# A change to a kernel

A Trainium2 kernel in raw Bass. Each change is traced through the code before it is run; then its result is given, and at the end why.

## The inputs

From the reference program:

~~~python
D_MODEL = 2048
BATCH = 1
SEQ = 256
DEPTH = 1
CTX_LEN = 256
GRID_W = 64
GLA_HEADS = 4
GLA_V_WIDTH = D_MODEL // 2
GLA_K_WIDTH = GLA_V_WIDTH // 2
GLA_HEAD_K = GLA_K_WIDTH // GLA_HEADS
GLA_HEAD_V = GLA_V_WIDTH // GLA_HEADS
GLA_GATE_RANK = 16
GLA_GATE_TEMP = 16.0
GLA_CHUNK = 64
HY_WIDTH = D_MODEL // 2
HY_EMB_DIM = 33
HY_FILTER_HIDDEN = 64
HY_N_INNER = 2
HY_FAST_DECAY = 0.3
HY_SLOW_DECAY = 1.5
HY_DECAY_TARGET = 1e-2
FFN_HIDDEN = ((8 * D_MODEL // 3 + 255) // 256) * 256
NORM_EPS = 1e-6
IN_SIZES = (GLA_K_WIDTH, GLA_K_WIDTH, GLA_V_WIDTH, GLA_GATE_RANK, GLA_GATE_RANK,
            GLA_V_WIDTH, 3 * HY_WIDTH, 2 * D_MODEL)
IN_WIDTH = sum(IN_SIZES)
IN_OFFSETS = tuple(sum(IN_SIZES[:i + 1]) for i in range(len(IN_SIZES) - 1))
CTX_COL_START = IN_SIZES[0]
CTX_COL_END = sum(IN_SIZES[:5])
kernel_name = "hybrid_gla_hyena_dit_layer"
~~~

The reference program's inputs, by name, type and shape:

~~~text
x: float32 [1, 256, 2048]
c: float32 [1, 2048]
ctx: float32 [1, 256, 2048]
c_ctx: float32 [2048]
w_ada: float32 [1, 2048, 12288]
b_ada: float32 [1, 12288]
norm_pre_mix: float32 [1, 2048]
norm_post_mix: float32 [1, 2048]
norm_pre_ffn: float32 [1, 2048]
norm_post_ffn: float32 [1, 2048]
w_in: float32 [1, 2048, 10272]
gla_wg_f: float32 [1, 16, 512]
gla_bg_f: float32 [1, 512]
gla_wg_b: float32 [1, 16, 512]
gla_bg_b: float32 [1, 512]
gla_norm: float32 [1, 256]
hy_short_w: float32 [1, 3, 3072]
hy_short_b: float32 [1, 3072]
hy_emb_w: float32 [1, 33, 64]
hy_emb_b: float32 [1, 64]
hy_mlp_w: float32 [1, 2, 64, 64]
hy_mlp_b: float32 [1, 2, 64]
hy_freq: float32 [1, 3, 64]
hy_out_w: float32 [1, 64, 2048]
hy_skip: float32 [1, 1024]
p_gla: float32 [1, 1024, 2048]
p_hy: float32 [1, 1024, 2048]
w_out: float32 [1, 2048, 2048]
ffn_gate: float32 [1, 2048, 5632]
ffn_up: float32 [1, 2048, 5632]
ffn_down: float32 [1, 5632, 2048]
~~~

## The kernel

This version passes the check below. Parts that the changes do not touch are left out, as marked.

~~~python
import math
from contextlib import ExitStack
import numpy as np
import concourse.bass as bass
from concourse import mybir
D, SEQ, CTX = 2048, 256, 256
HEADS, DK, DV, RANK = 4, 128, 256, 16
KW_, VW_ = HEADS * DK, HEADS * DV
CHUNK, TEMP = 64, 16.0
HY, EMB, HID = 1024, 33, 64
FFN = 5632
EPS = 1e-6
P = 128
KD = D // P
C_Q, C_K, C_V, C_LR = 0, KW_, 2 * KW_, 2 * KW_ + VW_
C_G = C_LR + 2 * RANK
C_ZH = C_G + VW_
C_MG = C_ZH + 3 * HY
K_ID, K_ONE, K_TRI, K_TRC, K_REL, K_FWD = 0, 128, 256, 640, 896, 1408
K_END = K_FWD + 1024
def layer(nc, x, c, ctxt, c_ctx, w_ada, b_ada, n_pre_mix, n_post_mix, n_pre_ffn, n_post_ffn, w_in,
          wg_f, bg_f, wg_b, bg_b, gla_norm, sh_w, sh_b, emb_w, emb_b, mlp_w, mlp_b, freq, out_w,
# ... lines 23 to 25 left out
    ALU, ACT = mybir.AluOpType, mybir.ActivationFunctionType
    MUL, ADD, SUB = ALU.mult, ALU.add, ALU.subtract
    es = ExitStack()
    with es:
        def sem(name):
            return es.enter_context(nc.semaphore(name))
        KB = 1024
        O_RAW, O_HI, O_LO, O_A2, O_ACC, O_GB = 0, 16 * KB, 32 * KB, 48 * KB, 56 * KB, 64 * KB
        O_HX, O_RC, O_M, O_C = 72 * KB, 104 * KB, 136 * KB, 192 * KB
        O_COL = O_C + K_END * 4
        O_EVC = O_COL + 1728
        ARENA = O_EVC + 2048
        es.enter_context(nc.sbuf_tensor("arena", [P, ARENA], u8))
        BASE = nc.sbuf_base - ARENA
        def at(name, off, shape, dt=f32):
            return nc.alloc_sbuf_tensor_at(name, shape, dt, offset=BASE + off)
# ... lines 42 to 46 left out
        grow = at("grow", O_GB, [P, D])
# ... lines 48 to 113 left out
        hx2 = at("hx2", O_HX, [P, KD, 512], f32r)
        hf = at("hf", O_M, [P, FFN // P, SEQ])
        ft = at("ft", O_M + 44 * KB, [P, 4, 512])
        hs = at("hs", O_RC + 16 * KB, [P, 4, 512], f32r)
        yo = at("yo", O_HX, [P, 2, D])
        junk2 = at("junk2", O_M, [P, 2, D])
        cp = at("cp", O_C, [P, K_END])
        col1 = at("col1", O_COL, [P, P])
        col2 = at("col2", O_COL + 512, [P, 112])
        modc = at("modc", O_COL + 960, [P, 6, KD])
        cs = at("cs", O_COL + 1344, [P, 2, KD])
        st = at("st", O_COL + 1472, [P, 40])
        pick = st[:, 36:39]
        eps = at("eps", O_COL + 1632, [P, 1])
        ident = cp[:, K_ID:K_ID + P]
        ones = cp[:, K_ONE:K_ONE + P]
# ... lines 130 to 135 left out
        G_NORM, SH_W, SH_B, SKIP, L_B, L_F = 0, 2, 74, 98, 106, 109
        ps = es.enter_context(nc.psum_tensor("ps", [P, 4096], f32))
        def bank(b, n=1):
            return ps[:, 512 * b:512 * (b + n)]
        def halves(b, part):
            return bank(b, 2).rearrange("p (t h n) -> p t h n", t=2, h=2)[:, :, part, :]
        kk_dram = nc.dram_tensor("kk_dram", [P, 4 * HY], f32, kind="Internal").ap()
        s_const = sem("s_const")
        s_vec = sem("s_vec")
        s_zero = sem("s_zero")
        s_pick = sem("s_pick")
        s_toks = sem("s_toks")
        s_win = sem("s_win")
        ada_in = [sem(f"ada_in{i}") for i in range(4)]
        ada_mm, ada_sum = sem("ada_mm"), sem("ada_sum")
        s_id, s_vec1 = sem("s_id"), sem("s_vec1")
        t_sem = {e: sem(f"start_{e}") for e in "pda"}
        m_pe, m_act, m_dve = sem("m_pe"), sem("m_act"), sem("m_dve")
        w_in_s = [sem(f"w_in{i}") for i in range(4)]
        hi_done, lo_done, mm_done = sem("hi_done"), sem("lo_done"), sem("mm_done")
        ev_act, ev_dve, gate_done = sem("ev_act"), sem("ev_dve"), sem("gate_done")
        x_sem = {e: sem(f"step_{e}") for e in "pda"}
        a2_in = [sem(f"a2_in{i}") for i in range(2)]
        a2_done = sem("a2_done")
        s_wgz, s_kks, s_kkl, s_inv = sem("s_wgz"), sem("s_kks"), sem("s_kkl"), sem("s_inv")
        s_row = [sem(f"s_row{i}") for i in range(4)]
        s_x1 = sem("s_x1")
        j_act, j_dve, j_pe = sem("j_act"), sem("j_dve"), sem("j_pe")
        j_sum, j_xn, w_sq = sem("j_sum"), sem("j_xn"), sem("w_sq")
        n_pe, n_act, n_dve = sem("n_pe"), sem("n_act"), sem("n_dve")
        f_act, f_add, f_up = sem("f_act"), sem("f_add"), sem("f_up")
        f_silu, f_dve = sem("f_silu"), sem("f_dve")
        hs_hi, hs_lo = sem("hs_hi"), sem("hs_lo")
        e_act, e_dve = sem("e_act"), sem("e_dve")
        y_done = sem("y_done")
        y_sq, y_row = sem("y_sq"), sem("y_row")
        s_out = sem("s_out")
        c_act, c_dve, c_pe = sem("c_act"), sem("c_dve"), sem("c_pe")
        GROUPS = ([("lr", 0, 4), ("kv", 0, 8), ("kv", 1, 8), ("kv", 2, 8)]
                  + [("q", i, 4) for i in range(2)] + [("g", i, 4) for i in range(4)]
                  + [("zh", i, 4) for i in (4, 5, 6, 7, 8, 9, 10, 11, 0, 1, 2, 3)]
                  + [("mg", i, 4) for i in range(16)] + [("p", i, 4) for i in range(8)]
                  + [("w", i, 16) for i in range(2)])
        UNITS = [(n, kind, i, q, q == cnt - 1) for n, (kind, i, cnt) in enumerate(GROUPS)
                 for q in range(cnt)]
        NM = len(UNITS)
        NG = FFN // 256
        NF = 8 * NG
        LAG = 3
        N_GRP = {kind: [n for n, gr in enumerate(GROUPS) if gr[0] == kind] for kind, _, _ in GROUPS}
        def last_unit(n):
            return sum(cnt for _, _, cnt in GROUPS[:n + 1]) - 1
        def banks_of(n):
            kind, i, _ = GROUPS[n]
            if kind == "lr":
                return 4
            if kind in ("kv", "p", "w"):
                return 4 * (i % 2)
            return 4 + 2 * (n % 2)
        STEPS = [("red", 0, 32, "pd"), ("decay", 1, 34, "pad"), ("ctxw", 0, 36, "pad"),
                 ("ctxs", 0, 38, "pa"), ("decay", 0, 41, "pad"), ("kstate", 0, 43, "pad"),
                 ("kturn", 0, 45, "pad")]
        for h in range(HEADS):
            STEPS += [("cum", h, 47 + 8 * h, "pad"), ("score", h, 50 + 8 * h, "pd"),
                      ("mix", h, 53 + 8 * h, "pa")]
        STEPS += [("sumsq", 0, 80, "pda"), ("onorm", 0, 82, "d"), ("onorm", 1, 84, "d"),
                  ("onorm", 2, 86, "d"), ("onorm", 3, 88, "d"), ("uturn", 0, 91, "pa"),
                  ("red", 1, 93, "pd")]
        STEPS += [("dft", i, 97 + 5 * i, "pd") for i in range(4)]
        STEPS += [("idft", 0, 118, "pd"), ("idft", 1, 122, "pd"), ("cut", 0, 128, "d"),
                  ("cut", 1, 134, "d"), ("red", 2, 153, "pd"), ("row", 0, 158, "d")]
        PLACE = {(0, 0): 0, (0, 2): 1, (1, 1): 2, (1, 2): 3, (0, 1): 4, (1, 0): 5}
        def stepno(name, i=0):
            return next(n for n, s in enumerate(STEPS) if s[:2] == (name, i))
        def steps_at(u):
            return [n for n, s in enumerate(STEPS) if s[2] == u]
        def upto(table, engine, n):
            return sum(engine in s[3] for s in table[:n + 1])
        def enter_step(eng, me, table, sems, n):
            order = table[n][3]
            k = order.index(me)
            for e in (order[:k] if k else "pda"):
                v = upto(table, e, n if k else n - 1)
                if v and (k or e != me):
                    eng.wait_ge(sems[e], v)
# ... lines 221 to 223 left out
        def a2_at(u):
            return [a for a, v in enumerate(A2_AT) if v == u]
        START = [("turn", 0, -9, "pda"), ("turn", 1, 3, "pd")]
        START += [("sine", i, 4 + 2 * i, "pda") for i in range(3)]
        START += [("filt", i, 10 + 2 * i, "pd") for i in range(2)]
        START += [("square", 0, 12, "a"), ("rows", 0, 15, "pa"), ("norm", 0, 17, "d"),
                  ("spec", 0, 18, "pa"), ("cols", 0, 21, "pd"), ("spec", 1, 22, "pa"),
                  ("rows", 1, 31, "pa"), ("cols", 1, 32, "pd")]
        def startno(name, i=0):
            return next(n for n, s in enumerate(START) if s[:2] == (name, i))
        EARLY = {0: (5, 8), 1: (9, 12)}
        def start_at(u):
            return [n for n, s in enumerate(START) if s[2] == u]
        N_ADA = 32
        ADA_PE = 1280
        def ada_done(eng, n):
            eng.wait_ge(ada_sum, 2 * n + 2)
            eng.wait_ge(ada_mm, n + 1)
        block = es.enter_context(nc.Block())
        def unit_source(u):
            n, kind, i, q, last = UNITS[u]
            w3 = w_in.rearrange("(k p) n -> p k n", p=P)
            if kind == "lr":
                return w3[:, 4 * q:4 * q + 4, C_LR:C_LR + P], 4
            if kind == "kv":
                return w3[:, 2 * q:2 * q + 2, C_K + 512 * i:C_K + 512 * (i + 1)], 2
            if kind in ("q", "g", "zh", "mg"):
                c0 = {"q": C_Q, "g": C_G, "zh": C_ZH, "mg": C_MG}[kind] + 256 * i
                return w3[:, 4 * q:4 * q + 4, c0:c0 + 256], 4
            if kind == "p":
                w = (p_gla if q < 2 else p_hy).rearrange("(k p) n -> p k n", p=P)
                return w[:, 4 * (q % 2):4 * (q % 2) + 4, 256 * i:256 * (i + 1)], 4
            return w_out.rearrange("(k p) n -> p k n", p=P)[:, q:q + 1, 1024 * i:1024 * (i + 1)], 1
        @block.sync
        def _(sp):
# ... lines 259 to 279 left out
            for uu in range(NM):
                if uu >= 4:
                    sp.wait_ge(hi_done, uu - 3)
                    sp.wait_ge(lo_done, uu - 3)
                srcw, kt_n = unit_source(uu)
                width = srcw.shape[1] * srcw.shape[2]
# ... lines 286 to 298 left out
            with sp.Fori(0, NG // 2) as it:
                for j in range(16):
                    w3 = (gate3, up3)[j // 4 % 2]
                    sp.wait_ge(hi_done, it * 16 + (NM + j - 3))
                    sp.wait_ge(lo_done, it * 16 + (NM + j - 3))
                    sp.dma_start(raw[:, j % 4, :].rearrange("p (k n) -> p k n", k=4),
                                 w3[:, 4 * (j % 4):4 * (j % 4) + 4,
                                    bass.ds(it * 512 + 256 * (j // 8), 256)]
                                 ).then_inc(w_in_s[j % 4], 16)
            with sp.Fori(0, FFN // P // 4) as it:
                for j in range(8):
                    sp.wait_ge(hi_done, it * 8 + (NM + NF + j - 3))
                    sp.wait_ge(lo_done, it * 8 + (NM + NF + j - 3))
                    sp.dma_start(raw[:, j % 4, :],
                                 w_down[bass.ds(it * 512 + P * (j // 2), P),
                                        1024 * (j % 2):1024 * (j % 2) + 1024]
                                 ).then_inc(w_in_s[j % 4], 16)
            for t in range(2):
                for hh in range(2):
                    sp.wait_ge(e_dve, 1 + 2 * t + hh)
                    sp.dma_start(out[P * t:P * (t + 1), 1024 * hh:1024 * (hh + 1)],
                                 yo[:, t, 1024 * hh:1024 * (hh + 1)]).then_inc(s_out, 16)
            sp.wait_ge(s_out, 64)
        @block.gpsimd
        def _(pool):
            pool.dma_start(outw[:], out_w).then_inc(s_win, 16)
            pool.dma_start(win[:], k_win.rearrange("(t p) n -> p t n", p=P)).then_inc(s_win, 16)
            pool.wait_ge(s_zero, 3)
            for dst, srcw in ((wgz[0:RANK, 0:KW_], wg_f), (wgz[RANK:2 * RANK, KW_:2 * KW_], wg_b),
                              (wgz[32:33, 0:KW_], bg_f), (wgz[32:33, KW_:2 * KW_], bg_b)):
                pool.dma_start(dst, srcw).then_inc(s_wgz, 16)
            pool.wait_ge(t_sem["a"], upto(START, "a", startno("spec", 1)))
            pool.dma_start(kk_dram, kk[:].rearrange("p a b n -> p (a b n)")).then_inc(s_kks, 16)
            for e in "pda":
                pool.wait_ge(x_sem[e], upto(STEPS, e, stepno("onorm", 3)))
            pool.wait_ge(s_kks, 16)
            pool.dma_start(kk2[:].rearrange("p a b n -> p (a b n)"), kk_dram).then_inc(s_kkl, 16)
            pool.dma_start(inv[:], k_inv.rearrange("k p n -> p k n")).then_inc(s_inv, 16)
            pool.wait_ge(x_sem["d"], upto(STEPS, "d", stepno("dft", 3)))
            pool.dma_start(grow[:], b_ada[:, 2 * D:3 * D].broadcast_to([P, D])).then_inc(s_row[0], 16)
            pool.wait_ge(x_sem["p"], upto(STEPS, "p", stepno("red", 2)))
            pool.dma_start(acc[:], n_post_mix.broadcast_to([P, D])).then_inc(s_row[1], 16)
            pool.wait_ge(ev_dve, N_GRP["w"][0])
            pool.dma_start(x1[:], x.rearrange("(t p) n -> p t n", p=P)).then_inc(s_x1, 16)
            pool.wait_ge(j_dve, 4)
            pool.dma_start(grow[:], b_ada[:, 5 * D:6 * D].broadcast_to([P, D])).then_inc(s_row[2], 16)
            pool.wait_ge(j_pe, 1)
            pool.dma_start(acc[:], n_post_ffn.broadcast_to([P, D])).then_inc(s_row[3], 16)
        @block.scalar
        def _(act):
            mine = [0]
            def link(ins):
                mine[0] += 1
                ins.then_inc(c_act, 1)
                act.wait_ge(c_act, mine[0])
# ... lines 354 to 364 left out
            def start_step(n):
# ... lines 366 to 373 left out
                elif name == "rows":
                    if i:
                        act.wait_ge(t_sem["p"], upto(START, "p", startno("cols")))
                    nc.scalar.activation(modrow[:], ps[0:2, 0:D], ACT.Copy).then_inc(done, 1)
                elif name == "spec":
                    nc.scalar.activation(kk[:, i].rearrange("p a n -> p (a n)"), bank(4, 4),
                                         ACT.Copy).then_inc(done, 1)
                elif name == "square":
# ... lines 382 to 385 left out
                    nc.scalar.activation(st[:, 4:8], st[:, 0:4], ACT.Sqrt, bias=eps[:, 0:1],
                                         scale=1.0 / D).then_inc(done, 1)
            for n in start_at(-9):
                if "a" in START[n][3]:
# ... lines 390 to 394 left out
            def cut_high(uu):
                act.wait_ge(w_in_s[uu % 4], 16 * (uu // 4 + 1))
                if uu >= 4:
                    act.wait_ge(mm_done, uu - 3)
                width = 512 if UNITS[uu][1] == "lr" else 1024
                nc.scalar.activation(hi[:, uu % 4, 0:width], raw[:, uu % 4, 0:width], ACT.Copy
                                     ).then_inc(hi_done, 1)
# ... lines 402 to 441 left out
            def gates(n):
                act.wait_ge(ev_dve, n + 1)
                i = GROUPS[n][1]
                nc.scalar.activation(mg[:, 2 * i:2 * i + 2], mg[:, 2 * i:2 * i + 2], ACT.Sigmoid
                                     ).then_inc(gate_done, 1)
            def step(n):
# ... lines 448 to 451 left out
                if name == "decay":
                    act.wait_ge(s_kks, 16)
                    link(nc.scalar.activation(flat_a, bank(0, 4), ACT.Abs))
                    link(nc.scalar.activation(flat_a, flat_a, ACT.Exp, scale=-1.0))
                    nc.scalar.activation(flat_a, flat_a, ACT.Ln, bias=1.0).then_inc(done, 1)
                elif name in ("ctxw", "kstate"):
                    nc.scalar.activation(flat_a, bank(0, 4), ACT.Exp).then_inc(done, 1)
# ... lines 459 to 464 left out
                elif name == "cum":
# ... lines 466 to 468 left out
                    nc.scalar.activation(em[:].rearrange("p a b n -> p (a b) n"), r, ACT.Exp,
                                         scale=-1.0).then_inc(done, 1)
                elif name == "mix":
                    nc.scalar.activation(ot[:, 2 * i:2 * i + 2, :],
                                         bank(0).rearrange("p (e n) -> p e n", e=2), ACT.Copy)
                    nc.scalar.activation(o2[:], bank(0).rearrange("p (e n) -> p e n", e=2),
                                         ACT.Square).then_inc(done, 1)
                elif name == "sumsq":
                    act.wait_ge(ev_dve, N_GRP["g"][-1] + 1)
                    nc.scalar.activation(ssq[:], ssq[:], ACT.Sqrt, bias=eps[:, 0:1], scale=1.0 / DV)
                    nc.scalar.activation(g[:], g[:], ACT.Silu).then_inc(done, 1)
                elif name == "uturn":
                    nc.scalar.activation(ut[:].rearrange("p a n -> p (a n)"), bank(0, 4), ACT.Copy
                                         ).then_inc(done, 1)
            for uu in range(NM):
                if uu not in EARLY:
                    cut_high(uu)
# ... lines 486 to 493 left out
            def first_high(uu):
                act.wait_ge(w_in_s[uu % 4], 16 * (uu // 4 + 1))
                act.wait_ge(mm_done, uu - 3)
                nc.scalar.activation(hi[:, uu % 4, :], raw[:, uu % 4, :], ACT.Copy
                                     ).then_inc(hi_done, 1)
            evac(N_GRP["w"][1])
            act.wait_ge(j_sum, 1)
            nc.scalar.activation(st[:, 18:20], st[:, 16:18], ACT.Sqrt, bias=eps[:, 0:1],
                                 scale=1.0 / D).then_inc(j_act, 1)
            for t in range(2):
                act.wait_ge(j_dve, 5 + t)
                nc.scalar.activation(xn[:, t, :], x1[:, t, :], ACT.Square,
                                     accum_out=st[:, 22 + t:23 + t]).then_inc(j_act, 1)
                if t == 0:
                    for uu in (NM, NM + 1):
                        first_high(uu)
            act.wait_ge(j_act, 3)
            nc.scalar.activation(st[:, 24:26], st[:, 22:24], ACT.Sqrt, bias=eps[:, 0:1],
                                 scale=1.0 / D).then_inc(j_act, 1)
            for uu in (NM + 2, NM + 3):
                first_high(uu)
            for j in range(KD):
# ... lines 516 to 518 left out
                nc.scalar.activation(evt2[:, j % 2, :], bank(4 + j % 4)[:, 0:256], ACT.Identity,
                                     bias=modc[:, 5, j:j + 1], scale=modc[:, 4, j:j + 1]
                                     ).then_inc(n_act, 1)
            def high_at(base_u, j, slot, it=None, per=16):
                uu = base_u + j
                off = 0 if it is None else it * per
                use = 0 if it is None else it * (per // 4 * 16)
                act.wait_ge(w_in_s[slot], use + 16 * (uu // 4 + 1))
                act.wait_ge(mm_done, off + (uu - 3))
                nc.scalar.activation(hi[:, slot, :], raw[:, slot, :], ACT.Copy).then_inc(hi_done, 1)
            with act.Fori(0, NG // 2) as it:
                for j in range(4, 20):
                    high_at(NM, j, j % 4, it)
                    if j in (10, 18):
                        k = (j - 10) // 8
                        act.wait_ge(mm_done, it * 16 + (NM + 8 * k + 8))
                        act.wait_ge(f_dve, it * 2 + (k + 1))
                        nc.scalar.activation(ft[:, 0].rearrange("p (t n) -> p t n", t=2),
                                             halves(4 * k, 1), ACT.Copy)
                        nc.scalar.activation(ft[:, 1].rearrange("p (t n) -> p t n", t=2),
                                             halves(4 * k + 2, 1), ACT.Copy).then_inc(f_act, 1)
                    if j in (11, 19):
                        k = (j - 11) // 8
                        act.wait_ge(f_add, it * 2 + (k + 1))
                        nc.scalar.activation(ft[:, 2], ft[:, 2], ACT.Silu).then_inc(f_silu, 1)
            def hidden_high(kt_i, slot, it=None):
                if kt_i >= 4:
                    if it is None:
                        act.wait_ge(mm_done, NM + NF + 2 * (kt_i - 3))
                    else:
                        act.wait_ge(mm_done, it * 8 + (NM + NF + 2 * (kt_i - 3)))
                src = hf[:, kt_i, :] if it is None else \
                    hf[:, bass.ds(it * 4 + kt_i, 1), :].rearrange("p a n -> p (a n)")
                nc.scalar.activation(hs[:, slot, 0:256], src, ACT.Copy).then_inc(hs_hi, 1)
            act.wait_ge(f_dve, 2)
            for k in range(2):
                hidden_high(k, k)
            for j in range(4, 8):
                if j % 2 == 0:
                    hidden_high(j // 2, j // 2)
                high_at(NM + NF, j, j % 4)
            with act.Fori(0, (FFN // P - 4) // 4) as it:
                for j in range(8, 16):
                    if j % 2 == 0:
                        hidden_high(j // 2, j // 2 % 4, it)
                    high_at(NM + NF, j, j % 4, it, 8)
            for t in range(2):
                act.wait_ge(y_done, t + 1)
                nc.scalar.activation(junk2[:, t, :], bank(4 * t, 4), ACT.Square,
                                     accum_out=st[:, 28 + t:29 + t]).then_inc(y_sq, 1)
            act.wait_ge(y_sq, 2)
            nc.scalar.activation(st[:, 30:32], st[:, 28:30], ACT.Sqrt, bias=eps[:, 0:1],
                                 scale=1.0 / D).then_inc(e_act, 1)
        @block.vector
        def _(dve):
            mine = [0]
            V = nc.vector
            def link(ins):
                mine[0] += 1
                ins.then_inc(c_dve, 1)
                dve.wait_ge(c_dve, mine[0])
            V.memset(vrow2[:], 0.0).then_inc(s_zero, 1)
            V.memset(eps[:], EPS).then_inc(s_zero, 1)
            for k, v in enumerate((1.0, 0.0, 1.0)):
                V.memset(pick[:, k:k + 1], v).then_inc(s_pick, 1)
            def start_step(n):
                name, i, _, order = START[n]
                enter_step(dve, "d", START, t_sem, n)
                done = t_sem["d"]
                if name == "turn":
                    if i == 0:
                        V.tensor_copy(col1[:], bank(4)[:, 0:P]).then_inc(done, 1)
                    else:
                        V.tensor_copy(col2[:], bank(5)[:, 0:112]).then_inc(done, 1)
                elif name == "sine":
                    big = 1.5 * 2.0 ** 23
                    link(V.tensor_scalar(hdt[:, 0, :], ps[0:HID, 2048:2304],
                                         col2[0:HID, L_B + i:L_B + i + 1],
                                         col2[0:HID, L_F + i:L_F + i + 1], ADD, MUL))
                    link(V.tensor_scalar(hdt[:, 1, :], hdt[:, 0, :], 1.0 / (2.0 * math.pi), big,
                                         MUL, ADD))
                    link(V.tensor_scalar(hdt[:, 1, :], hdt[:, 1, :], -big, None, ADD))
                    link(V.scalar_tensor_tensor(hdt[:, 2, :], hdt[:, 1, :], -TWO_PI[0],
                                                hdt[:, 0, :], MUL, ADD))
                    link(V.scalar_tensor_tensor(hdt[:, 0, :], hdt[:, 1, :], -TWO_PI[1],
                                                hdt[:, 2, :], MUL, ADD))
# ... lines 605 to 608 left out
                elif name == "filt":
# ... lines 610 to 616 left out
                    V.tensor_tensor(filt_o[:, i, :], filt_f[:], filt_b[:], SUB).then_inc(done, 1)
                elif name == "cols":
                    for k in range(2):
                        m = bank(4)[:, 0:2 * KD].rearrange("p (j k) -> p k j", k=2)[:, k, :]
# ... lines 621 to 628 left out
                elif name == "norm":
                    link(V.reciprocal(st[:, 8:12], st[:, 4:8]))
                    V.memset(wgz[:], 0.0).then_inc(s_zero, 1)
                    for t in range(4):
                        ins = V.tensor_scalar(toks[:, t, :], toks[:, t, :], st[:, 8 + t:9 + t],
                                              None, MUL)
                    ins.then_inc(done, 1)
# ... lines 636 to 654 left out
            def cut_low(slot, width=1024):
                V.tensor_tensor(lo[:, slot, 0:width], raw[:, slot, 0:width],
                                hi[:, slot, 0:width].bitcast(f32), SUB).then_inc(lo_done, 1)
            def unit_low(uu):
                dve.wait_ge(hi_done, uu + 1)
                cut_low(uu % 4, 512 if UNITS[uu][1] == "lr" else 1024)
# ... lines 661 to 725 left out
            def gated(i):
                dve.wait_ge(mm_done, last_unit(N_GRP["w"][i]) + 1)
                if i == 0:
                    dve.wait_ge(x_sem["d"], upto(STEPS, "d", stepno("row")))
                for t in range(2):
                    if t:
                        dve.wait_ge(w_sq, i + 1)
                    V.tensor_tensor(yt[:, t, 1024 * i:1024 * (i + 1)], bank(4 * i + 2 * t, 2),
                                    grow[:, 1024 * i:1024 * (i + 1)], MUL).then_inc(j_dve, 1)
            def a2(a):
                r = a % 32
# ... lines 737 to 750 left out
            def step(n):
# ... lines 752 to 762 left out
                elif name == "red":
                    dve.wait_ge(s_row[0], 16)
                    V.tensor_tensor(grow[:], bank(0, 4), grow[:], ADD).then_inc(done, 1)
                elif name == "row":
                    dve.wait_ge(s_row[1], 16)
                    V.tensor_tensor(grow[:], grow[:], acc[:], MUL).then_inc(done, 1)
                elif name == "decay":
                    dst = lac if i else la
# ... lines 771 to 850 left out
                elif name == "cut":
                    src, dst = ((ot, ohl), (yhy, yhl))[i]
                    link(V.tensor_copy(dst[:, :, 0:256], src[:]))
                    V.tensor_tensor(dst[:, :, 256:512], src[:], dst[:, :, 0:256].bitcast(f32), SUB
                                    ).then_inc(done, 1)
            for uu in range(NM):
                if uu not in EARLY:
                    unit_low(uu)
# ... lines 859 to 870 left out
            dve.wait_ge(ev_act, N_GRP["w"][1] + 1)
            V.tensor_tensor(st[:, 16:18], st[:, 12:14], st[:, 14:16], ADD).then_inc(j_sum, 1)
            dve.wait_ge(j_act, 1)
            link(V.reciprocal(st[:, 20:22], st[:, 18:20]))
            dve.wait_ge(s_x1, 16)
            dve.wait_ge(j_dve, 4)
            for t in range(2):
                V.scalar_tensor_tensor(x1[:, t, :], yt[:, t, :], st[:, 20 + t:21 + t],
                                       x1[:, t, :], MUL, ADD).then_inc(j_dve, 1)
            dve.wait_ge(j_pe, 1)
            dve.wait_ge(s_row[2], 16)
            V.tensor_tensor(grow[:], bank(0, 4), grow[:], ADD).then_inc(f_up, 2)
            dve.wait_ge(j_act, 4)
            link(V.reciprocal(st[:, 26:28], st[:, 24:26]))
            for k in range(2):
                cols = slice(1024 * k, 1024 * (k + 1))
                for t in range(2):
                    ins = V.tensor_scalar(xn[:, t, cols], x1[:, t, cols], st[:, 26 + t:27 + t],
                                          None, MUL)
                ins.then_inc(j_xn, 1)
            for j in range(KD):
                if j % 4 == 2:
                    dve.wait_ge(hi_done, NM + j // 4 + 1)
                    cut_low(j // 4)
                dve.wait_ge(n_act, j + 1)
                if j == 0:
                    dve.wait_ge(mm_done, NM)
                link(V.tensor_copy(hx2[:, j, 0:256], evt2[:, j % 2, :]))
                V.tensor_tensor(hx2[:, j, 256:512], evt2[:, j % 2, :],
                                hx2[:, j, 0:256].bitcast(f32), SUB).then_inc(n_dve, 1)
            dve.wait_ge(s_row[3], 16)
            dve.wait_ge(f_up, 2)
            V.tensor_tensor(grow[:], grow[:], acc[:], MUL).then_inc(f_dve, 1)
            def low_at(uu, slot, it=None, per=16):
                dve.wait_ge(hi_done, (uu + 1) if it is None else it * per + (uu + 1))
                cut_low(slot)
            with dve.Fori(0, NG // 2) as it:
                for j in range(4, 20):
                    low_at(NM + j, j % 4, it)
                    if j in (10, 18):
                        k = (j - 10) // 8
                        dve.wait_ge(f_act, it * 2 + (k + 1))
                        V.tensor_tensor(ft[:, 2].rearrange("p (t n) -> p t n", t=2),
                                        halves(4 * k, 0),
                                        ft[:, 0].rearrange("p (t n) -> p t n", t=2), ADD
                                        ).then_inc(f_add, 1)
                        V.tensor_tensor(ft[:, 3].rearrange("p (t n) -> p t n", t=2),
                                        halves(4 * k + 2, 0),
                                        ft[:, 1].rearrange("p (t n) -> p t n", t=2), ADD
                                        ).then_inc(f_up, 1)
                    if j in (11, 19):
                        k = (j - 11) // 8
                        dve.wait_ge(f_silu, it * 2 + (k + 1))
                        dve.wait_ge(f_up, it * 2 + (k + 3))
                        V.tensor_tensor(hf[:, bass.ds(it * 4 + 2 * k, 2), :],
                                        ft[:, 2].rearrange("p (t n) -> p t n", t=2),
                                        ft[:, 3].rearrange("p (t n) -> p t n", t=2), MUL
                                        ).then_inc(f_dve, 1)
            def hidden_low(kt_i, slot, it=None):
                dve.wait_ge(hs_hi, (kt_i + 1) if it is None else it * 4 + (kt_i + 1))
                src = hf[:, kt_i, :] if it is None else \
                    hf[:, bass.ds(it * 4 + kt_i, 1), :].rearrange("p a n -> p (a n)")
                V.tensor_tensor(hs[:, slot, 256:512], src, hs[:, slot, 0:256].bitcast(f32), SUB
                                ).then_inc(hs_lo, 1)
            for k in range(2):
                hidden_low(k, k)
            for j in range(4, 8):
                if j % 2 == 0:
                    hidden_low(j // 2, j // 2)
                low_at(NM + NF + j, j % 4)
            with dve.Fori(0, (FFN // P - 4) // 4) as it:
                for j in range(8, 16):
                    if j % 2 == 0:
                        hidden_low(j // 2, j // 2 % 4, it)
                    low_at(NM + NF + j, j % 4, it, 8)
            for t in range(2):
                dve.wait_ge(y_sq, t + 1)
                V.tensor_tensor(yo[:, t, :], bank(4 * t, 4), grow[:], MUL).then_inc(y_row, 1)
            dve.wait_ge(e_act, 1)
            link(V.reciprocal(st[:, 32:34], st[:, 30:32]))
            dve.wait_ge(y_row, 2)
            for t in range(2):
                for k in range(2):
                    cols = slice(1024 * k, 1024 * (k + 1))
                    V.scalar_tensor_tensor(yo[:, t, cols], yo[:, t, cols], st[:, 32 + t:33 + t],
                                           x1[:, t, cols], MUL, ADD).then_inc(e_dve, 1)
        @block.tensor
        def _(pe):
            mm, turn = nc.tensor.matmul, nc.tensor.transpose
            def start_step(n):
                name, i, _, order = START[n]
                enter_step(pe, "p", START, t_sem, n)
                done = t_sem["p"]
                if name == "turn" and i == 0:
                    pe.wait_ge(s_vec1, 16 * 6)
                    pe.wait_ge(s_id, 16)
                    turn(bank(4)[:, 0:P], vrow1[:], ident).then_inc(done, 1)
                elif name == "turn":
                    pe.wait_ge(s_vec, 16 * 7)
                    pe.wait_ge(s_const, 16 * 4)
                    turn(bank(5)[:, 0:112], vrow2[:], ident[0:112, 0:112]).then_inc(done, 1)
                elif name == "sine":
                    w, v = (embw[:], ztile[:]) if i == 0 else (mlpw[:, i - 1, :], hdn[:, (i - 1) % 2, :])
                    mm(ps[0:HID, 2048:2304], w, v, start=True, stop=True).then_inc(done, 1)
                elif name == "filt":
                    if i == 0:
                        pe.wait_ge(s_win, 32)
                    for k in range(4):
                        ins = mm(bank(4 + k), hdn[:, 0, P * i:P * (i + 1)],
                                 outw[:, 512 * k:512 * (k + 1)], start=True, stop=True)
                    ins.then_inc(done, 1)
                elif name == "spec":
                    for k, src in enumerate((filt_e, filt_o)):
                        for half in range(2):
                            for t in range(2):
                                ins = mm(bank(4 + 2 * k + half),
                                         fwd[:, t, 256 * k + P * i:256 * k + P * (i + 1)],
                                         src[:, t, 512 * half:512 * (half + 1)],
                                         start=(t == 0), stop=(t == 1))
                    ins.then_inc(done, 1)
                elif name == "rows":
# ... lines 992 to 998 left out
                    ins.then_inc(done, 1)
                elif name == "cols":
                    for j in range(KD):
                        ins = turn(bank(4)[:, 2 * j:2 * j + 2], modrow[:, P * j:P * (j + 1)],
# ... lines 1003 to 1022 left out
            def turn_tokens(j):
                if j >= 4:
                    pe.wait_ge(m_act, j - 3)
                for t in range(4):
                    ins = turn(bank(j % 4)[:, P * t:P * (t + 1)], toks[:, t, P * j:P * (j + 1)],
                               ident)
                ins.then_inc(m_pe, 1)
            def tile_products(b, slot, c0, feat, k, first, last):
                mm(bank(b), hi[:, slot, c0:c0 + P], feat[:, k, :], start=first, stop=False)
                return mm(bank(b)[:, 0:256], lo[:, slot, c0:c0 + P], feat[:, k, 0:256],
                          start=False, stop=last)
            def token_products(b, feat, t, k, slot, c0, first, last):
                h_, l_ = feat[:, k, P * t:P * (t + 1)], feat[:, k, 256 + P * t:256 + P * (t + 1)]
                w_h, w_l = hi[:, slot, c0:c0 + 512], lo[:, slot, c0:c0 + 512]
                mm(bank(b), h_, w_h, start=first, stop=False)
                mm(bank(b), h_, w_l, start=False, stop=False)
                return mm(bank(b), l_, w_h, start=False, stop=last)
            def unit(uu):
                n, kind, i, q, _ = UNITS[uu]
                b, slot = banks_of(n), uu % 4
                if q == 0:
# ... lines 1044 to 1050 left out
                    if kind == "kv" and i == 0:
                        pe.wait_ge(m_dve, KD)
                pe.wait_ge(lo_done, uu + 1)
                if kind == "lr":
                    for kq in range(4):
# ... lines 1056 to 1088 left out
            def step(n):
# ... lines 1090 to 1192 left out
                elif name == "dft":
                    f, half = i // 2, i % 2
                    for ri in range(2):
                        for t in range(2):
                            ins = mm(bank(ri), fwd[:, t, 256 * ri + P * f:256 * ri + P * (f + 1)],
                                     ut[:, t, 512 * half:512 * (half + 1)], start=(t == 0),
                                     stop=(t == 1))
                elif name == "idft":
# ... lines 1201 to 1208 left out
            def head_squares():
                for e in range(2):
                    ins = mm(bank(3)[:, 0:SEQ], ones, o2[:, e, :], start=(e == 0), stop=(e == 1))
                return ins
            for j in range(KD):
                turn_tokens(j)
                for uu, (_, after) in EARLY.items():
                    if after == j:
                        unit(uu)
            for uu in range(NM):
                if uu not in EARLY:
                    unit(uu)
# ... lines 1221 to 1226 left out
            for q in range(4):
                ins = mm(bank(q), ones, acc[:, 512 * q:512 * (q + 1)], start=True, stop=True)
            ins.then_inc(j_pe, 1)
            def ffn_unit(j, it=None):
                k, up, q = j // 8, j // 4 % 2, j % 4
                if j % 8 == 0:
                    pe.wait_ge(f_up, k + 1 if it is None else it * 2 + (k + 3))
                pe.wait_ge(lo_done, NM + j + 1 if it is None else it * 16 + (NM + 16 + j + 1))
                for kq in range(4):
                    if it is None and j < 4:
                        pe.wait_ge(n_dve, 4 * q + kq + 1)
                    for t in range(2):
                        ins = tile_products(4 * k + 2 * up + t, q, 256 * kq + P * t, hx2,
                                            4 * q + kq, q == kq == 0, 4 * q + kq == KD - 1)
                ins.then_inc(mm_done, 1)
# ... lines 1242 to 1247 left out
                if j >= 4:
                    pe.wait_ge(n_act, j - 3)
                for t in range(2):
                    ins = turn(bank(4 + j % 4)[:, P * t:P * (t + 1)], xn[:, t, P * j:P * (j + 1)],
                               ident)
                ins.then_inc(n_pe, 1)
                if j in (7, 11):
                    ffn_unit(j // 4 - 1)
            for j in range(2, 8):
                ffn_unit(j)
            pe.wait_ge(n_act, KD)
            for j in range(8, 16):
                ffn_unit(j)
            with pe.Fori(0, NG // 2 - 1) as it:
                for j in range(16):
                    ffn_unit(j, it)
            def down(kts, it=None):
                for kt_i in kts:
                    off = 0 if it is None else it
                    pe.wait_ge(hs_lo, (kt_i + 1) if it is None else it * 4 + (kt_i + 1))
                    for half in range(2):
                        uu = NM + NF + 2 * kt_i + half
                        pe.wait_ge(lo_done, (uu + 1) if it is None else it * 8 + (uu + 1))
                        for t in range(2):
                            for s in range(2):
                                ins = token_products(4 * t + 2 * half + s, hs, t, kt_i % 4,
                                                     uu % 4, 512 * s, kt_i == 0,
                                                     kt_i == FFN // P - 1)
                        ins.then_inc(mm_done, 1)
            pe.wait_ge(f_up, NG + 2)
            down(range(4))
            with pe.Fori(0, FFN // P // 4 - 2) as it:
                down(range(4, 8), it)
            down(range(FFN // P - 4, FFN // P - 1))
            kt_i = FFN // P - 1
            pe.wait_ge(hs_lo, kt_i + 1)
            pe.wait_ge(lo_done, NM + NF + 2 * kt_i + 2)
            for t in range(2):
                for half in range(2):
                    for s in range(2):
                        ins = token_products(4 * t + 2 * half + s, hs, t, kt_i % 4,
                                             2 * (kt_i % 2) + half, 512 * s, False, True)
                ins.then_inc(y_done, 1)
TWO_PI = (6.28125, float(np.float32(0.0019350051879882812)), 2 * math.pi - 6.28125 - 0.0019350051879882812)
def constants():
    f = np.float32
    j, i = np.meshgrid(np.arange(P), np.arange(P), indexing="ij")
    same = j // CHUNK == i // CHUNK
    tau = 1.0 / TEMP
    pack = np.zeros((P, K_END), f)
    pack[:, K_ID:K_ID + P] = j == i
    pack[:, K_ONE:K_ONE + P] = 1.0
    for n, m in enumerate((j > i, j < i, j >= 0)):
        pack[:, K_TRI + P * n:K_TRI + P * (n + 1)] = m * tau
    for n, m in enumerate((j > i, j < i)):
        pack[:, K_TRC + P * n:K_TRC + P * (n + 1)] = (m & same) * tau
    refs = (j % CHUNK <= CHUNK // 2 - 1, j % CHUNK >= CHUNK // 2)
    for n, m in enumerate((j <= i, j >= i)):
        up_to = (m & same).astype(f)
        pack[:, K_REL + 256 * n:K_REL + 256 * n + P] = (up_to - (refs[n] & same)) * tau
        pack[:, K_REL + 256 * n + P:K_REL + 256 * (n + 1)] = up_to * tau
    t, k = np.arange(SEQ)[:, None], np.arange(SEQ)[None, :]
    w = 2 * np.pi * (k + 0.5) * t / (2 * SEQ)
    fwd = np.concatenate([np.cos(w), -np.sin(w)], axis=1).astype(f)
    pack[:, K_FWD:] = fwd.reshape(2, P, 512).transpose(1, 0, 2).reshape(P, 1024)
    inv = np.concatenate([np.cos(w.T), -np.sin(w.T)], axis=0) / SEQ
    step = np.arange(SEQ - 1, dtype=f) / f(SEQ - 1)
    tt = np.concatenate([step, np.ones(1, f)])[:, None]
    wpos = f(2.0 * math.pi / SEQ) * np.arange(SEQ, dtype=f)[:, None]
    bands = (EMB - 1) // 2
    s2 = np.arange(bands - 1, dtype=f) / f(bands - 1)
    fr = np.concatenate([(f(1e-4) * (f(1) - s2) + f(bands - 1) * s2).astype(f), [f(bands - 1)]]).astype(f)[None, :]
    z = np.concatenate([tt, np.cos(fr * wpos), -np.sin(fr * wpos)], axis=-1).astype(f)
    lo_, hi_ = math.log(0.3) / 1e-2, math.log(1.5) / 1e-2
    s3 = np.arange(HY - 1, dtype=f) / f(HY - 1)
    deltas = np.abs(np.concatenate([f(lo_) * (f(1) - s3) + f(hi_) * s3, [f(hi_)]]).astype(f))
    win = np.exp(-tt * deltas[None, :]).astype(f)
    return {"k_pack": pack, "k_inv": inv.astype(f).reshape(4, P, SEQ),
            "k_zt": np.ascontiguousarray(z.T), "k_win": win}
_INS = ["x", "c", "ctx", "c_ctx", "w_ada", "b_ada", "norm_pre_mix", "norm_post_mix", "norm_pre_ffn",
# ... lines 1328 to 1330 left out
def kernel(**inputs):
# ... lines 1332 to 1334 left out
    from concourse.bass_utils import run_bass_kernel_spmd as _run
    nc = _bacc.Bacc("TRN2", target_bir_lowering=False, num_devices=1)
    arrays, args = {}, []
    for name in _INS:
# ... lines 1339 to 1346 left out
        args.append(nc.dram_tensor(f"in_{name}", a.shape, _mybir.dt.from_np(a.dtype),
                                   kind="ExternalInput").ap())
    for name, a in constants().items():
        arrays[name] = a
        args.append(nc.dram_tensor(name, a.shape, _mybir.dt.from_np(a.dtype),
                                   kind="ExternalInput").ap())
    args.append(nc.dram_tensor("out_0", (SEQ, D), _mybir.dt.float32, kind="ExternalOutput").ap())
    layer(nc, *args)
    r = _run(nc, [arrays], core_ids=[0])
    return r.results[0]["out_0"].reshape(1, SEQ, D)
~~~

## The check

Each version is built for the chip and then run in the instruction-level simulator with its race detector on. The run must end, and the outputs must be finite and agree with the reference within bounds. A version can fail by a data race, a semaphore race, a deadlock, NaN or inf, wrong values, a read of memory that it has not written, or a refusal by the build. The simulator fills memory that was never written with NaN and refuses most reads of bytes that still belong to an earlier tile. The race detector takes semaphore waits and drains, with what follows from them, as order. Queue order serves between TensorE's matmuls and transposes, except in the row-tile case below; on another engine it does not order a compute instruction's write after an earlier compute instruction's read, whatever the distance. It also counts as data races, when nothing orders them, two engines on one PSUM bank and 32-partition quadrant, reads included; two matmuls from different row tiles of one tiling mode into one bank and quadrant; and two Pool instructions in which different Q7 cores both read or both write the same 16 partitions, the cores being counted from each operand's start partition. A wait on an engine's compute instruction covers its earlier compute instructions. Most reads of SBUF or PSUM bytes last written under another tensor's name are refused, padding included.

## Change 1, to the kernel above

~~~diff
--- before.py
+++ after.py
@@ -168,7 +168,7 @@
         hs_hi, hs_lo = sem("hs_hi"), sem("hs_lo")
         e_act, e_dve = sem("e_act"), sem("e_dve")
         y_done = sem("y_done")
-        y_sq, y_row = sem("y_sq"), sem("y_row")
+        y_sq, y_row, y_sum = sem("y_sq"), sem("y_row"), sem("y_sum")
         s_out = sem("s_out")
         c_act, c_dve, c_pe = sem("c_act"), sem("c_dve"), sem("c_pe")
         GROUPS = ([("lr", 0, 4), ("kv", 0, 8), ("kv", 1, 8), ("kv", 2, 8)]
@@ -562,13 +562,18 @@
                     if j % 2 == 0:
                         hidden_high(j // 2, j // 2 % 4, it)
                     high_at(NM + NF, j, j % 4, it, 8)
-            for t in range(2):
-                act.wait_ge(y_done, t + 1)
-                nc.scalar.activation(junk2[:, t, :], bank(4 * t, 4), ACT.Square,
-                                     accum_out=st[:, 28 + t:29 + t]).then_inc(y_sq, 1)
-            act.wait_ge(y_sq, 2)
-            nc.scalar.activation(st[:, 30:32], st[:, 28:30], ACT.Sqrt, bias=eps[:, 0:1],
-                                 scale=1.0 / D).then_inc(e_act, 1)
+            nc.scalar.activation(st[:, 19:20], eps[:, 0:1], ACT.Sqrt)
+            for t, half, finished in ((0, 1, 1), (0, 0, 1), (1, 0, 2), (1, 1, 3)):
+                act.wait_ge(y_done, finished)
+                nc.scalar.activation(junk2[:, t, 1024 * half:1024 * (half + 1)],
+                                     bank(4 * t + 2 * half, 2), ACT.Square,
+                                     accum_out=st[:, 28 + 2 * t + half:29 + 2 * t + half]
+                                     ).then_inc(y_sq, 1)
+                if half != t:
+                    continue
+                act.wait_ge(y_sum, t + 1)
+                nc.scalar.activation(st[:, 34 + t:35 + t], st[:, 32 + t:33 + t], ACT.Sqrt,
+                                     bias=eps[:, 0:1], scale=1.0 / D).then_inc(e_act, 1)
         @block.vector
         def _(dve):
             mine = [0]
@@ -943,17 +948,31 @@
                     if j % 2 == 0:
                         hidden_low(j // 2, j // 2 % 4, it)
                     low_at(NM + NF + j, j % 4, it, 8)
-            for t in range(2):
-                dve.wait_ge(y_sq, t + 1)
-                V.tensor_tensor(yo[:, t, :], bank(4 * t, 4), grow[:], MUL).then_inc(y_row, 1)
-            dve.wait_ge(e_act, 1)
-            link(V.reciprocal(st[:, 32:34], st[:, 30:32]))
-            dve.wait_ge(y_row, 2)
-            for t in range(2):
-                for k in range(2):
-                    cols = slice(1024 * k, 1024 * (k + 1))
-                    V.scalar_tensor_tensor(yo[:, t, cols], yo[:, t, cols], st[:, 32 + t:33 + t],
+            def scaled_row(t, half):
+                cols = slice(1024 * half, 1024 * (half + 1))
+                V.tensor_tensor(yo[:, t, cols], bank(4 * t + 2 * half, 2), grow[:, cols], MUL
+                                ).then_inc(y_row, 1)
+            def finish_tile(t):
+                dve.wait_ge(y_sq, 2 * t + 2)
+                V.tensor_tensor(st[:, 32 + t:33 + t], st[:, 28 + 2 * t:29 + 2 * t],
+                                st[:, 29 + 2 * t:30 + 2 * t], ADD).then_inc(y_sum, 1)
+                if t:
+                    scaled_row(1, 1)
+                dve.wait_ge(e_act, t + 1)
+                link(V.reciprocal(st[:, 12 + t:13 + t], st[:, 34 + t:35 + t]))
+                dve.wait_ge(y_row, 2 * t + 2)
+                for half in range(2):
+                    cols = slice(1024 * half, 1024 * (half + 1))
+                    V.scalar_tensor_tensor(yo[:, t, cols], yo[:, t, cols], st[:, 12 + t:13 + t],
                                            x1[:, t, cols], MUL, ADD).then_inc(e_dve, 1)
+            dve.wait_ge(y_done, 1)
+            scaled_row(0, 0)
+            scaled_row(0, 1)
+            finish_tile(0)
+            dve.wait_ge(y_done, 2)
+            scaled_row(1, 0)
+            dve.wait_ge(y_done, 3)
+            finish_tile(1)
         @block.tensor
         def _(pe):
             mm, turn = nc.tensor.matmul, nc.tensor.transpose
@@ -1278,16 +1297,20 @@
             down(range(4))
             with pe.Fori(0, FFN // P // 4 - 2) as it:
                 down(range(4, 8), it)
-            down(range(FFN // P - 4, FFN // P - 1))
-            kt_i = FFN // P - 1
-            pe.wait_ge(hs_lo, kt_i + 1)
-            pe.wait_ge(lo_done, NM + NF + 2 * kt_i + 2)
-            for t in range(2):
-                for half in range(2):
+            down(range(FFN // P - 4, FFN // P - 2))
+            def last_products(t, half):
+                for kt_i in (FFN // P - 2, FFN // P - 1):
+                    pe.wait_ge(hs_lo, kt_i + 1)
+                    pe.wait_ge(lo_done, NM + NF + 2 * kt_i + half + 1)
                     for s in range(2):
                         ins = token_products(4 * t + 2 * half + s, hs, t, kt_i % 4,
-                                             2 * (kt_i % 2) + half, 512 * s, False, True)
-                ins.then_inc(y_done, 1)
+                                             2 * (kt_i % 2) + half, 512 * s, False,
+                                             kt_i == FFN // P - 1)
+                return ins
+            last_products(0, 0)
+            last_products(0, 1).then_inc(y_done, 1)
+            last_products(1, 0).then_inc(y_done, 1)
+            last_products(1, 1).then_inc(y_done, 1)
 TWO_PI = (6.28125, float(np.float32(0.0019350051879882812)), 2 * math.pi - 6.28125 - 0.0019350051879882812)
 def constants():
     f = np.float32
~~~

### Trace

1. The hunks in order.
   - Semaphores: `y_sum` is added beside `y_sq` and `y_row`.
   - ScalarE tail: a dummy `Sqrt` goes into `st[:, 19:20]`. Four half-tile Squares follow, in the order (0,1), (0,0), (1,0), (1,1), from banks 2-3, 0-1, 4-5, 6-7 into `junk2`, with sums in `st` 28..31. A Sqrt per tile goes from `st` 32+t to 34+t.
   - VectorE tail: `scaled_row` reads two banks and `grow` and writes `yo`. `finish_tile` adds, takes a reciprocal into `st` 12+t and finishes `yo`.
   - TensorE tail: `down` stops before kt 42. `last_products` does kt 42 and 43 per (t, half), and `y_done` now reaches 3.

2. TensorE counts. NM = 4+24+8+16+48+64+32+32 = 228, NF = 8*22 = 176 and FFN // P = 44. `down(range(4))`, nine loop trips (kt 4..39) and `down(range(42 - 2, 42))` cover kt 0..41, which is 84 increments of `mm_done` above NM+NF. Does any wait need the increments lost at kt 42?
   - `high_at` in its last trip (it=9, j=15) waits for 72 + NM+NF+15-3 = NM+NF+84. That is met exactly by kt 41.
   - `hidden_high` last waits for 72 + NM+NF+8 = NM+NF+80.
   - The sync queue does not wait on `mm_done`; its `w_down` loads wait on `hi_done` and `lo_done` only.
   No waiter is starved, and there is no hang here.

3. Slots and order in `last_products`. For kt 42 the weight slots are 0 and 1, and for kt 43 they are 2 and 3. Since NM+NF = 404 is a multiple of 4, these equal `uu % 4` for offsets 84..87. The `hs` slots are 42%4=2 and 43%4=3. The waits `lo_done >= NM+NF+2*kt_i+half+1` are 85 and 87 for half 0, and 86 and 88 for half 1, each naming the unit that is read. `start` is False and `stop` is set at kt 43, so all 44 contributions still accumulate in each bank. Nothing refills slots 0..3 afterwards, because the loops end at offset 87. The products are right.

4. What `y_done` covers. The first increment is on (0,1)'s last matmul and comes after (0,0). TensorE matmuls start and complete in program order, as the Trainium skill's TensorE page states, so value 1 covers banks 0-3, value 2 covers banks 4-5 and value 3 covers banks 6-7. The Squares wait 1, 1, 2, 3, which matches. TensorE writing banks 4-7 while readers use 0-3 shares no bank. Producer to reader is ordered.

5. Reused SBUF bytes.
   - `yo` is 16 KiB at O_HX over `hx2`. `y_done` follows every `hx2` read on TensorE, and each tile of `yo` is written whole before its reads.
   - `junk2` covers hf rows 0..15. Its old readers finished before `hs_hi` and `hs_lo` let TensorE reach `y_done`. Its four pieces are disjoint.
   Both are closed by `y_done`.

6. The `st` columns.
   - Column 19 was read by the reciprocal into 20:22, which is linked before `j_dve` 5. ScalarE waits for that `j_dve` value much earlier than the dummy Sqrt, so its write is safe.
   - Columns 12 and 13 were last read by the add that increments `j_sum`. ScalarE waits for `j_sum` and then raises `j_act`, on which VectorE waits, so the later reciprocal is ordered after that read.
   - Columns 28..35 fit in 40 and miss `pick` at 36:39.
   - `y_sq >= 2t+2` gates the add, `y_sum >= t+1` gates the Sqrt and `e_act >= t+1` gates the reciprocal, which is linked before use.
   The statistics chain is sound.

7. Handshake progress. ScalarE raises `y_sq` to 2 and waits `y_sum` 1. VectorE issues two row products, sees `y_sq` 2 and raises `y_sum` 1. ScalarE raises `e_act` to 1. For tile 1, `y_sq` reaches 4, then `y_sum` 2 and `e_act` 2. `y_row` is 2 for tile 0 and 4 for tile 1, since `scaled_row(1, 1)` is issued before that wait. `e_dve` still gives the output DMAs 1..4 in order. There is no cycle. Each counter is incremented by compute instructions of one engine, so the values are unambiguous.

8. Does anything separate ScalarE and VectorE on PSUM in tile 0? The old line `dve.wait_ge(y_sq, t + 1)` came before the product over `bank(4 * t, 4)`. It is gone. After `dve.wait_ge(y_done, 1)` VectorE issues `scaled_row(0, 0)` on banks 0-1 and `scaled_row(0, 1)` on banks 2-3, with no further wait. ScalarE after `y_done` 1 issues Square (0,1) on banks 2-3 and Square (0,0) on banks 0-1, with no wait on `y_row`. The opposite orders stagger the two engines in time, yet no semaphore joins them. The first common point is `dve.wait_ge(y_sq, 2)`, which comes after both row products were issued. It does not put a Square before them. In the other direction, ScalarE meets `y_sum` only after both Squares. So Square (0,0) and `scaled_row(0, 0)` on banks 0-1 are unordered in all four quadrants, and so are Square (0,1) and `scaled_row(0, 1)` on banks 2-3.

9. Does it matter that both only read? The Trainium skill's PSUM page says two engines on one bank and quadrant at once collide, reads against reads included, and that colliding readers mostly get wrong data. The check counts such unordered pairs as data races.

10. Tile 1. `scaled_row(1, 0)` waits only for `y_done` 2, and Square (1,0) waits for the same, both on banks 4-5. `finish_tile(0)` before it depends on ScalarE's first Sqrt, which precedes Square (1,0), so this pair is unordered too. `scaled_row(1, 1)` comes after `dve.wait_ge(y_sq, 4)`, so banks 6-7 are ordered.

11. Operand legality. Each row product takes one PSUM input and `grow` from SBUF. The two-column add takes SBUF inputs that both start at partition 0. The activations read two fp32 banks and write SBUF. Nothing here calls for a refusal.

12. Weighing. Counts, slots, SBUF reuse and the handshake close. What remains are three bank pairs (0-1, 2-3, 4-5) that ScalarE and VectorE read without order, because the `y_sq` wait was moved behind the row products. The tile 0 pairs are met first and do not depend on left-out lines. The forecast is a reported data race on PSUM banks; only a detector that looks at actual overlap in time could let the stagger through.

Verdict before the run: it fails with a data race (chance of passing: 7 in 100).

### Result

The version failed with a data race.

~~~text
PsumBankConflict: PSUM bank conflict (core 0): Activation READ(ps) and the earlier DVE READ(ps) both use PSUM bank 2, partitions 0-31, and nothing orders them: the earlier instruction is DVE instruction #1221 and engine Activation is only synchronized with DVE instructions through #1219.
Prior Instruction I-4723 : DVE TensorTensor out=[dt.float32@yo_124_set+1024:[[4096, 128], [1, 1024]]] in=[dt.float32@ps_set+1024:[[4096, 128], [1, 1024]], dt.float32@grow_54_set+1024:[[2048, 128], [1, 1024]]] op=AluOpType.mult  update:S[y_row]++1
Current Instruction I-2744 : ACT Activation wait:S[y_done]>=1 out=[dt.float32@junk2_125_set+1024:[[4096, 128], [1, 1024]], dt.float32@st_131_set+29:[[40, 128], [1, 1]]] in=[dt.float32@ps_set+1024:[[4096, 128], [1, 1024]], 0, 1, 0] func=ActivationFunctionType.Square  update:S[y_sq]++1
~~~

## Trying a fix

Step 8 found this fault: DVE instruction #1221 is `scaled_row(0, 1)`, and the Activation is Square (0,1), both at `ps+1024`, bank 2; Activation's order reaches only DVE #1219. A repair must order that pair, banks 0-1, and step 10's banks 4-5, without serialising whole tiles.

~~~diff
--- before.py
+++ after.py
@@ -566,4 +566,6 @@
             for t, half, finished in ((0, 1, 1), (0, 0, 1), (1, 0, 2), (1, 1, 3)):
                 act.wait_ge(y_done, finished)
+                if (t, half) == (0, 0):
+                    act.wait_ge(y_row, 1)
                 nc.scalar.activation(junk2[:, t, 1024 * half:1024 * (half + 1)],
                                      bank(4 * t + 2 * half, 2), ACT.Square,
@@ -968,7 +970,9 @@
             dve.wait_ge(y_done, 1)
             scaled_row(0, 0)
+            dve.wait_ge(y_sq, 1)
             scaled_row(0, 1)
             finish_tile(0)
             dve.wait_ge(y_done, 2)
+            dve.wait_ge(y_sq, 3)
             scaled_row(1, 0)
             dve.wait_ge(y_done, 3)
~~~

In tile 0 each engine reads its first bank pair alone, and then both swap through `y_sq` 1 and `y_row` 1. Each of those first reads needs only `y_done` 1, so no cycle arises. `y_sq` 3 orders banks 4-5; its Square needs only `y_sum` 1 and `y_done` 2, both reachable earlier. `y_sq` 4 already orders banks 6-7. No counter total changes. The remaining risk is a second fault hidden in left-out lines, such as a user of the reused `st` columns. Chance of passing: 92 in 100.

The patched version passed the check.

The pass confirms that the three waits together close the race in the simulator; no run tested one of them alone, and the patched version was not run on a chip. The patch cures the fault. It gives up the free overlap of the two readers on one bank pair, while tile 0 still lets them work on different pairs. `dve.wait_ge(y_done, 2)` is now implied by `y_sq` 3.

## Why change 1 failed

The rule that decides the case is that two engines on one PSUM bank and quadrant must be ordered even when both only read. It comes from the check and the Trainium skill's PSUM page. Before the change, `dve.wait_ge(y_sq, t + 1)` stood ahead of each row product and supplied that order.

A chip would be at risk too: whether these reads would overlap in time there is not run.

The trace in hindsight. Step 8 decided it and listed the reported pair; steps 9 and 10 hold as well. The result settles the doubt in step 12 about a detector that looks only at overlap in time: the stagger was not accepted as order. The further pairs on banks 0-1 and 4-5 are not in the message; the code shows them unordered, and the patched version orders both. Steps 2 and 6 lean in part on left-out lines for earlier counts and earlier uses of `st` columns.

To carry over. When a tail is split so that ScalarE and VectorE both read the same finished PSUM banks, look for an order by semaphores, direct or through other waits, between the two readers on each bank and quadrant that they share; a shared wait on TensorE's completion and opposite visiting orders give none.
